# A change to a kernel

A Trainium2 kernel in Tile for eight cores. Each change is traced through the code before it is run; then its result is given, and at the end why.

## The inputs

From the reference program:

~~~python
D_MODEL = 4096
BATCH = 1
SEQ = 256
DEPTH = 1
CHUNK = 64
WINDOW = 128
WIN_CHUNKS = WINDOW // CHUNK
ATTN_HEAD_DIM = 128
ATTN_Q_HEADS = D_MODEL // 256
ATTN_KV_HEADS = ATTN_Q_HEADS // 4
ATTN_WIDTH = ATTN_Q_HEADS * ATTN_HEAD_DIM
KV_WIDTH = ATTN_KV_HEADS * ATTN_HEAD_DIM
HGRN_HEADS = D_MODEL // 256
HGRN_EXPAND = 128
HGRN_HEAD_V = 128
HGRN_WIDTH = HGRN_HEADS * HGRN_EXPAND
HGRN_V_WIDTH = HGRN_HEADS * HGRN_HEAD_V
SPLITS = (ATTN_WIDTH, KV_WIDTH, KV_WIDTH, ATTN_WIDTH,
          HGRN_WIDTH, HGRN_WIDTH, HGRN_V_WIDTH, HGRN_V_WIDTH,
          D_MODEL, D_MODEL)
N_IN = int(sum(SPLITS))
SPLIT_POINTS = tuple(int(p) for p in np.cumsum(SPLITS)[:-1])
EPS = 1e-6
kernel_name = "hybrid_swa_sink_hgrn2_gated_merge"
_drawn_inputs = setup_float32
def setup_float32(seed: int = 0) -> dict:
    key = jax.random.key(0)
    ks = jax.random.split(key, 10)
    f32 = jnp.float32
    x = jax.random.normal(ks[0], (BATCH, SEQ, D_MODEL), f32)
    norm_gain = 1.0 + 0.02 * jax.random.normal(ks[1], (DEPTH, D_MODEL), f32)
    w_in = jax.random.normal(ks[2], (DEPTH, D_MODEL, N_IN), f32) * D_MODEL ** -0.5
    attn_sinks = 0.5 * jax.random.normal(ks[3], (DEPTH, ATTN_Q_HEADS), f32)
    lb_logits = jax.random.normal(ks[4], (DEPTH + 1, HGRN_WIDTH), f32)
    hgrn_norm_gain = 1.0 + 0.02 * jax.random.normal(ks[5], (DEPTH, HGRN_V_WIDTH), f32)
    w_up_attn = jax.random.normal(ks[6], (DEPTH, ATTN_WIDTH, D_MODEL), f32) * ATTN_WIDTH ** -0.5
    w_up_hgrn = jax.random.normal(ks[7], (DEPTH, HGRN_V_WIDTH, D_MODEL), f32) * HGRN_V_WIDTH ** -0.5
    w_out = jax.random.normal(ks[8], (DEPTH, D_MODEL, D_MODEL), f32) * D_MODEL ** -0.5
    final_norm_gain = 1.0 + 0.02 * jax.random.normal(ks[9], (D_MODEL,), f32)
    return {"x": x, "norm_gain": norm_gain, "w_in": w_in, "attn_sinks": attn_sinks,
            "lb_logits": lb_logits, "hgrn_norm_gain": hgrn_norm_gain,
            "w_up_attn": w_up_attn, "w_up_hgrn": w_up_hgrn, "w_out": w_out,
            "final_norm_gain": final_norm_gain}
def setup_float32(seed=0):
    import zlib
    import numpy as np
    out = dict(_drawn_inputs(seed))
    spreads = {}
    factors = {'norm_gain': 5.871, 'attn_sinks': 8.0, 'hgrn_norm_gain': 8.0, 'final_norm_gain': 2.81}
    for name, (base, spread) in spreads.items():
        noise = np.random.default_rng([zlib.crc32(name.encode()), seed]).standard_normal(out[name].shape)
        drawn = base * np.exp(spread * noise) if base else spread * noise
        out[name] = __import__('jax').numpy.asarray(drawn.astype(out[name].dtype))
    for name, factor in factors.items():
        out[name] = (out[name] * factor).astype(out[name].dtype)
    return out
def setup_inputs():
    return {k: jnp.asarray(v).astype(jnp.bfloat16) for k, v in setup_float32(0).items()}
~~~

## The kernel

This version passes the check below.

~~~python
import numpy as np
import concourse.bass as bass
from concourse import mybir
from concourse.masks import make_identity
from concourse.libnrt import PhysicalAddress, get_dma_mask_from_physical, logical_to_physical_core_id
BF = mybir.dt.bfloat16
F32 = mybir.dt.float32
U8 = mybir.dt.uint8
ALU = mybir.AluOpType
ACT = mybir.ActivationFunctionType
AX = mybir.AxisListType
C8 = ("core_a", "core_b", "hbm")
EPS = 1e-6
SCALE = 128 ** -0.5
LEVELS = [64, 32, 16, 8, 4, 2, 1]
def input_shard_spec():
    return {
        "attn_sinks": (None, C8),
        "lb_logits": (None, C8),
        "hgrn_norm_gain": (None, C8),
        "w_up_attn": (None, None, C8),
        "w_up_hgrn": (None, None, C8),
    }
def _level_masks():
    s = np.arange(128)[:, None]
    t = np.arange(128)[None, :]
    m = np.zeros((128, len(LEVELS) + 2, 64), np.uint8)
    for i, h in enumerate(LEVELS):
        right = (np.arange(128) // h) % 2 == 1
        m[:, i] = ((s // (2 * h) == t // (2 * h)) & ((s // h) % 2 == 0))[:, right]
    m[:, len(LEVELS):] = np.eye(128, dtype=np.uint8).reshape(128, 2, 64)
    return m
def kernel(tc, ins, outs):
    nc = tc.nc
    ET = mybir.EngineType
    SP, VE, SE, TE, PL = ET.SP, ET.DVE, ET.Activation, ET.PE, ET.Pool
    V, S, P, PE, SY = nc.vector, nc.scalar, nc.gpsimd, nc.tensor, nc.sync
    x = ins["x"][0]
    w_in = ins["w_in"][0]
    out = outs[0][0]
    pid = SY.partition_id()
    pidv = V.partition_id()
    masks_d = nc.inline_tensor(_level_masks(), name="masks_d")
    G8 = [list(range(8))]
    with (
        tc.sbuf_pool(name="cst", bufs=1) as c,
        tc.sbuf_pool(name="strm", bufs=6) as strm,
        tc.sbuf_pool(name="tmp", bufs=2) as tmp,
        tc.psum_pool(name="pj", bufs=3) as pj,
        tc.psum_pool(name="sm", bufs=3) as smp,
        tc.psum_pool(name="po", bufs=2) as po,
    ):
        ev_kv = c.tile([128, 8, 256], BF, name="ev_kv")
        ev_a = c.tile([128, 8, 512], BF, tag="ev_a", name="ev_a")
        ev_b = c.tile([128, 8, 512], BF, tag="ev_b", name="ev_b")
        ev_y = [c.tile([128, 8, 256], BF, name=f"ev_y{j}") for j in range(4)]
        ev_o = [c.tile([128, 8, n + 2], BF, name=f"ev_o{t}") for t, n in enumerate((512, 262, 262))]
        shared = [ev_kv[:], ev_a[:], ev_b[:]] + [e[:] for e in ev_y] + [e[:] for e in ev_o]
        ones_b = c.tile([128, 128], BF, name="ones_b")
        V.memset(ones_b[:], 1.0)
        prm = c.tile([32, 128], BF, name="prm")
        prm2 = c.tile([6, 128], BF, name="prm2")
        identb = c.tile([128, 128], BF, name="identb")
        xr = c.tile([128, 2, 4096], BF, tag="xr", name="xr")
        xv = x.rearrange("(t p) d -> p t d", p=128)
        make_identity(nc, identb[:])
        wf = [strm.tile([128, 16, 256], BF, tag="w", name=f"wf{i}") for i in range(2)]
        wqb = [strm.tile([128, 16, 256], BF, tag="w", name=f"wqb{i}") for i in range(2)]
        def xload(eng, i):
            eng.dma_start(out=xr[:, :, 512 * i:512 * i + 512], in_=xv[:, :, 512 * i:512 * i + 512])
        def head_load(w, col, k, n):
            SY.dma_start(out=w[k // 16][:, k % 16:k % 16 + n, :], in_=w_in[128 * k:128 * k + 128 * n, bass.ds(pid * 256 + col, 256)].rearrange("(k p) n -> p k n", p=128))
        with tc.manual_schedule(engines={SP, SE}):
            S.dma_start(out=prm[:], in_=ins["norm_gain"][0].rearrange("(k p) -> k p", p=128))
            xload(SY, 0)
            xload(SY, 1)
            xload(S, 2)
            for i in range(8):
                head_load(wf, 7168, 4 * i, 4)
                if i < 7:
                    head_load(wqb, 5120, 4 * i, 4)
                if i < 5:
                    xload(SY, i + 3)
            head_load(wqb, 5120, 28, 2)
            head_load(wqb, 5120, 30, 2)
            S.dma_start(out=prm2[0:4, :], in_=ins["lb_logits"][:, :].rearrange("l (h p) -> (l h) p", p=128))
            S.dma_start(out=prm2[4:6, :], in_=ins["hgrn_norm_gain"][0].rearrange("(h p) -> h p", p=128))
        xres = c.tile([128, 2, 256], BF, name="xres")
        def wload_in(col, ncols, k0, nk, name, parts=1):
            t = strm.tile([128, nk, ncols], BF, tag="w", name=name)
            n = nk // parts
            for i in range(parts):
                k1 = k0 + n * i
                SY.dma_start(out=t[:, n * i:n * i + n, :], in_=w_in[128 * k1:128 * (k1 + n), bass.ds(col, ncols)].rearrange("(k p) n -> p k n", p=128))
            return t
        ones_f = c.tile([128, 128], F32, name="ones_f")
        P.memset(ones_f[:], 1.0)
        epsc = c.tile([128, 2], F32, name="epsc")
        P.memset(epsc[:, 0:1], EPS)
        P.memset(epsc[:, 1:2], 128 * EPS)
        warm = c.tile([128, 2], F32, name="warm")
        S.activation(warm[:], epsc[:], ACT.Sqrt)
        AT = c.tile([128, 4, 128], BF, name="AT")
        P.memset(AT[:], 0.0)
        vmix = c.tile([128, 2, 128], BF, name="vmix")
        P.memset(vmix[:], 0.0)
        masks = c.tile([128, len(LEVELS) + 2, 64], U8, name="masks")
        sinkb = c.tile([128, 2], BF, name="sinkb")
        gainT = c.tile([128, 32], F32, name="gainT")
        ssq = c.tile([128, 2, 4], F32, name="ssq")
        xT = c.tile([128, 32, 256], BF, tag="xT", name="xT")
        fps = [po.tile([128, 256], F32, tag="o", name=f"fps{h}") for h in range(2)]
        def load_gain():
            prm_ps = smp.tile([128, 32], BF, tag="s", name="prm_ps")
            PE.transpose(prm_ps[:], prm[:], identb[0:32, 0:32])
            V.tensor_copy(gainT[:], prm_ps[:])
        prmT = c.tile([128, 6], F32, name="prmT")
        def load_prm2():
            prm2_ps = smp.tile([128, 6], BF, tag="s", name="prm2_ps")
            PE.transpose(prm2_ps[:], prm2[:], identb[0:6, 0:6])
            V.tensor_copy(prmT[:], prm2_ps[:])
        def xt_group(g):
            for half in range(2):
                pt = smp.tile([128, 2, 256], BF, tag="s", name=f"xT_ps{half}")
                k = 4 * g + 2 * half
                for kk in range(2):
                    for t in range(2):
                        PE.transpose(pt[:, kk, 128 * t:128 * t + 128], xr[:, t, 128 * (k + kk):128 * (k + kk) + 128], identb[:])
                for kk in range(2):
                    V.tensor_scalar(xT[:, k + kk, :], pt[:, kk, :], gainT[:, k + kk:k + kk + 1], None, ALU.mult)
            if g % 2:
                for t in range(2):
                    jk = tmp.tile([128, 1024], BF, tag="jk", name="jk", bufs=1)
                    S.activation(jk[:], xr[:, t, 512 * (g - 1):512 * g + 512], ACT.Square, accum_out=ssq[:, t, g // 2:g // 2 + 1])
        qps = [pj.tile([128, 256], F32, tag="p", name=f"qps{h}") for h in range(2)]
        def fq_group(g):
            for w, pss in ((wf, fps), (wqb, qps)):
                for h in range(2):
                    for k in range(4 * g, 4 * g + 4):
                        PE.matmul(pss[h][:], w[k // 16][:, k % 16, 128 * h:128 * h + 128], xT[:, k, :], start=k == 0, stop=k == 31)
        with tc.manual_schedule(engines={TE, VE, SE}):
            warm_ps = smp.tile([128, 128], F32, tag="s", name="warm_ps")
            def warm_up(n):
                for i in range(n):
                    PE.matmul(warm_ps[:], ones_b[:], ones_b[:], start=True, stop=True)
            warm_up(22)
            load_gain()
            for g in range(9):
                if g < 8:
                    xt_group(g)
                if g == 3:
                    load_prm2()
                if g >= 1:
                    fq_group(g - 1)
            ss = c.tile([128, 2], F32, name="ss")
            V.tensor_reduce(ss[:], ssq[:], AX.X, ALU.add)
            rs = c.tile([128, 2], F32, name="rs")
            S.activation(rs[:], ss[:], ACT.Sqrt, bias=epsc[:, 0:1], scale=1.0 / 4096)
            V.reciprocal(rs[:], rs[:])
            dg = c.tile([128, 2, 2, 128], BF, name="dg")
            for t in range(2):
                V.tensor_scalar(dg[:, 0, t, :], identb[:], rs[:, t:t + 1], None, ALU.mult)
                V.scalar_tensor_tensor(dg[:, 1, t, :], identb[:], rs[:, t:t + 1], dg[:, 0, t, :], ALU.mult, ALU.subtract)
            hg = c.tile([128, 2], F32, name="hg")
            V.tensor_scalar(hg[:], prmT[:, 4:6], 128.0 ** 0.5, None, ALU.mult)
            lb = c.tile([128, 2], F32, name="lb")
            V.tensor_tensor(lb[:], prmT[:, 2:4], prmT[:, 0:2], ALU.subtract)
            S.activation(lb[:], lb[:], ACT.Exp)
            V.tensor_scalar(lb[:], lb[:], 1.0, None, ALU.add)
            V.reciprocal(lb[:], lb[:])
            V.tensor_scalar(lb[:], lb[:], 2.0 ** -63, None, ALU.max)
            lc1 = c.tile([128, 2], F32, name="lc1")
            V.tensor_scalar(lc1[:], lb[:], -0.5, 0.5, ALU.mult, ALU.add)
            lc2 = c.tile([128, 2], F32, name="lc2")
            V.tensor_tensor(lc2[:], lb[:], lc1[:], ALU.add)
        RB = c.tile([128, 256], F32, name="RB")
        RBh = c.tile([128, 256], F32, name="RBh")
        def make_rb():
            rb_ps = smp.tile([128, 256], F32, tag="s", name="rb_ps")
            for i in range(2):
                PE.matmul(rb_ps[:], ones_b[:], dg[:, i, :, :].rearrange("p t n -> p (t n)"), start=i == 0, stop=i == 1)
            V.tensor_scalar(RBh[:], rb_ps[:], 0.5, None, ALU.mult)
            V.tensor_copy(RB[:], rb_ps[:])
        def proj_w(w0, w1, col, hooks={}):
            ps = pj.tile([128, 256], F32, tag="p", name="pj_ps")
            for k in range(32):
                if k in hooks:
                    hooks[k]()
                wt, kk = (w0, k) if w1 is None else ((w0, k) if k < 16 else (w1, k - 16))
                PE.matmul(ps[:], wt[:, kk, col:col + 128], xT[:, k, :], start=k == 0, stop=k == 31)
            return ps
        def wpair(col, name, parts=1):
            return [wload_in(col, 256, 0, 16, name + "0", parts), wload_in(col, 256, 16, 16, name + "1", parts)]
        with tc.collective(replica_groups=G8, shared_outs=shared, sems=12) as cc:
            def bcast(dst, src, i):
                n = cc.remote_dma_broadcast_einops(dst, src, remote_sem=cc.sems[i], repeat="R p f -> S p R f")
                cc.wait_inc(cc.sems[i], n, acquire=[dst])
            fg = tmp.tile([128, 2, 256], F32, tag="f2", name="fg", bufs=4)
            kb = c.tile([128, 2, 256], BF, name="kb")
            def f_evac():
                make_rb()
                ft = tmp.tile([128, 2, 256], F32, tag="f2", name="ft", bufs=4)
                for h in range(2):
                    V.tensor_tensor(ft[:, h, :], fps[h][:], RBh[:], ALU.mult)
                    S.activation(ft[:, h, :], ft[:, h, :], ACT.Tanh)
                    V.tensor_scalar(fg[:, h, :], ft[:, h, :], lc1[:, h:h + 1], lc2[:, h:h + 1], ALU.mult, ALU.add)
                    V.tensor_scalar(kb[:, h, :], fg[:, h, :], -1.0, 1.0, ALU.mult, ALU.add)
            def silu_evac(ps, z, r, h):
                V.tensor_tensor(z[:, h, :], ps[:], RBh[:], ALU.mult)
                th = tmp.tile([128, 256], F32, tag="th", name="th")
                S.activation(th[:], z[:, h, :], ACT.Tanh)
                V.scalar_tensor_tensor(r[:, h, :], th[:], 1.0, z[:, h, :], ALU.add, ALU.mult)
            def silu(col, name, dt, parts=1, hooks=({}, {})):
                w = wpair(col, "w" + name, parts)
                r = c.tile([128, 2, 256], dt, name="r" + name)
                z = tmp.tile([128, 2, 256], F32, tag="f2", name="z" + name, bufs=4)
                for h in range(2):
                    silu_evac(proj_w(w[0], w[1], 128 * h, hooks[h]), z, r, h)
                return r
            with tc.manual_schedule(engines={TE}):
                f_evac()
                qb = c.tile([128, 2, 256], BF, name="rqb")
                zq = tmp.tile([128, 2, 256], F32, tag="f2", name="zqb", bufs=4)
                for h in range(2):
                    silu_evac(qps[h], zq, qb, h)
                gl = tmp.tile([128, 2, 256], F32, tag="f2", name="gl", bufs=4)
                S.activation(gl[:], fg[:], ACT.Ln)
                Gc = c.tile([128, 2, 256], F32, name="Gc")
                for h in range(2):
                    V.tensor_tensor_scan(Gc[:, h, :], ones_f[:, 0:1].to_broadcast([128, 256]), gl[:, h, :], 0.0, ALU.mult, ALU.add)
                w = wpair(pid * 256 + 9216, "wi", 2)
                Vh = c.tile([128, 2, 256], BF, name="Vh")
                for t in range(2):
                    ps = pj.tile([128, 256], F32, tag="p", name="pj_ps")
                    for k in range(32):
                        PE.matmul(ps[:], xT[:, k, 128 * t:128 * t + 128], w[k // 16][:, k % 16, :], start=k == 0, stop=k == 31)
                    V.tensor_scalar(Vh[:, t, :], ps[:], rs[:, t:t + 1], None, ALU.mult)
                Gf = Gc[:].rearrange("p h t -> p (h t)")
                kf_ = kb[:].rearrange("p h t -> p (h t)")
                qf_ = qb[:].rearrange("p h t -> p (h t)")
                AXc = c.tile([128, 2, 128], BF, name="AXc")
                osq = c.tile([128, 2, 256], BF, name="osq")
                oun = c.tile([128, 2, 256], F32, name="oun")
                def level(li):
                    h = ([128] + LEVELS + [0])[li]
                    if h:
                        nb = 512 // (2 * h)
                        Gv = Gf.rearrange("p (b u) -> p b u", u=2 * h)
                        D = tmp.tile([128, nb, 2 * h], F32, tag="D", name="D")
                        V.tensor_tensor(D[:], Gv, Gv[:, :, h - 1:h].to_broadcast([128, nb, 2 * h]), ALU.subtract)
                        E = tmp.tile([128, nb, 2 * h], BF, tag="E", name="E")
                        S.activation(E[:, :, h:], D[:, :, h:], ACT.Exp)
                        S.activation(E[:, :, :h], D[:, :, :h], ACT.Exp, scale=-1.0)
                        T = tmp.tile([128, nb, 2 * h], BF, tag="T", name="T", bufs=3)
                        V.tensor_tensor(T[:, :, h:], E[:, :, h:], qf_.rearrange("p (b u) -> p b u", u=2 * h)[:, :, h:], ALU.mult)
                        V.tensor_tensor(T[:, :, :h], E[:, :, :h], kf_.rearrange("p (b u) -> p b u", u=2 * h)[:, :, :h], ALU.mult)
                        L = R = T[:].rearrange("p b u -> p (b u)")
                    else:
                        L, R = kf_, qf_
                    if h == 128:
                        aps = smp.tile([128, 2, 128], F32, tag="s", name="ax_ps")
                        for hd in range(2):
                            PE.matmul(aps[:, hd, :], L[:, 256 * hd:256 * hd + 128], R[:, 256 * hd + 128:256 * hd + 256], start=True, stop=True)
                        V.tensor_copy(AXc[:], aps[:])
                    elif h:
                        nbi = 64 // h
                        aps = smp.tile([128, 4, nbi, h], F32, tag="s", name="al_ps")
                        for i in range(4):
                            PE.matmul(aps[:, i], L[:, 128 * i:128 * i + 128], T[:, nbi * i:nbi * i + nbi, h:], start=True, stop=True)
                        mk = masks[:, li - 1, :].rearrange("p (b u) -> p b u", u=h).unsqueeze(1).to_broadcast([128, 4, nbi, h])
                        V.copy_predicated(AT[:].rearrange("p i (b u) -> p i b u", u=2 * h)[:, :, :, h:], mk, aps[:])
                    else:
                        aps = smp.tile([128, 4, 128], F32, tag="s", name="al_ps")
                        for i in range(4):
                            PE.matmul(aps[:, i, :], L[:, 128 * i:128 * i + 128], R[:, 128 * i:128 * i + 128], start=True, stop=True)
                        mk = masks[:, len(LEVELS):, :].rearrange("p a b -> p (a b)").unsqueeze(1).to_broadcast([128, 4, 128])
                        V.copy_predicated(AT[:], mk, aps[:])
                def h_out():
                    o_ps = smp.tile([128, 2, 256], F32, tag="s", name="o_ps")
                    for hd in range(2):
                        hs = slice(128 * hd, 128 * hd + 128)
                        PE.matmul(o_ps[:, hd, 0:128], Vh[:, 0, hs], AT[:, 2 * hd, :], start=True, stop=True)
                        PE.matmul(o_ps[:, hd, 128:256], Vh[:, 1, hs], AT[:, 2 * hd + 1, :], start=True, stop=False)
                        PE.matmul(o_ps[:, hd, 128:256], Vh[:, 0, hs], AXc[:, hd, :], start=False, stop=True)
                    S.activation(osq[:], o_ps[:], ACT.Square)
                    V.tensor_copy(oun[:], o_ps[:])
                def h_norm():
                    n_ps = smp.tile([128, 512], F32, tag="s", name="n_ps")
                    PE.matmul(n_ps[:], ones_b[:], osq[:].rearrange("p h t -> p (h t)"), start=True, stop=True)
                    rn = tmp.tile([128, 2, 256], F32, tag="f2", name="rn", bufs=4)
                    S.activation(rn[:].rearrange("p h t -> p (h t)"), n_ps[:], ACT.Ln, bias=epsc[:, 1:2])
                    S.activation(rn[:], rn[:], ACT.Exp, scale=-0.5)
                    V.tensor_tensor(oun[:], oun[:], rn[:], ALU.mult)
                wkv = wload_in(pid % 2 * 512 + pid // 2 * 128 + 2048, 128, 0, 32, "wkv")
                SY.dma_start(out=masks[:], in_=masks_d[:, :, :])
                SY.dma_start(out=sinkb[:], in_=ins["attn_sinks"][:, :].to_broadcast([128, 2]))
                kvm = c.tile([128, 256], BF, name="kvm")
                ps = proj_w(wkv, None, 0, {16: lambda: level(0), 24: lambda: level(1)})
                V.tensor_tensor(kvm[:], ps[:], RB[:], ALU.mult)
                bcast(ev_kv[:], kvm[:], 0)
                w = wpair(pid * 256, "wq")
                qa = c.tile([128, 2, 256], BF, name="qa")
                for h in range(2):
                    ps = proj_w(w[0], w[1], 128 * h, {k: (lambda l=2 + 4 * h + n: level(l)) for n, k in enumerate((2, 10, 18, 26) if h == 0 else (4, 14, 24))})
                    V.tensor_tensor(qa[:, h, :], ps[:], RB[:], ALU.mult)
                vt = c.tile([128, 2, 128], BF, name="vt")
                prb = c.tile([128, 4, 128], BF, name="prb")
                pT = c.tile([128, 4, 128], BF, name="pT")
                oa = c.tile([128, 2, 256], F32, name="oa")
                def att1():
                    kv = c.tile([128, 2, 256], BF, name="kv")
                    V.tensor_copy(kv[:], ev_kv[:, bass.ds(pidv // 2 * 2, 2), :])
                    v_ps = smp.tile([128, 2, 128], BF, tag="s", name="v_ps")
                    for t in range(2):
                        PE.transpose(v_ps[:, t, :], kv[:, 1, 128 * t:128 * t + 128], identb[:])
                    V.tensor_copy(vt[:], v_ps[:])
                    V.tensor_copy(vmix[0:64, :, :], v_ps[0:64, :, :])
                    V.tensor_copy(vmix[64:128, 1, :], v_ps[64:128, 0, :])
                    s_ps = smp.tile([128, 4, 128], F32, tag="s", name="s_ps")
                    for hd in range(2):
                        for t in range(2):
                            PE.matmul(s_ps[:, 2 * hd + t, :], qa[:, hd, 128 * t:128 * t + 128], kv[:, 0, 128 * t:128 * t + 128], start=True, stop=True)
                    for hd in range(2):
                        PE.matmul(s_ps[0:64, 2 * hd + 1, 64:128], qa[:, hd, 128:192], kv[:, 0, 64:128], start=True, stop=True)
                    for hd in range(2):
                        V.memset(s_ps[0:64, 2 * hd, 64:128], -1e30)
                    mx = c.tile([128, 4], F32, name="mx")
                    V.tensor_reduce(mx[:], s_ps[:], AX.X, ALU.max)
                    sk = sinkb[:].unsqueeze(2).to_broadcast([128, 2, 2])
                    nm = c.tile([128, 4], F32, name="nm")
                    V.scalar_tensor_tensor(nm[:].rearrange("p (h t) -> p h t", h=2), mx[:].rearrange("p (h t) -> p h t", h=2), SCALE, sk, ALU.mult, ALU.max)
                    V.tensor_scalar(nm[:], nm[:], -1.0, None, ALU.mult)
                    pr = tmp.tile([128, 4, 128], F32, tag="f2", name="pr", bufs=4)
                    den = c.tile([128, 4], F32, name="den")
                    for i in range(4):
                        S.activation(pr[:, i, :], s_ps[:, i, :], ACT.Exp, bias=nm[:, i:i + 1], scale=SCALE, accum_out=den[:, i:i + 1])
                    es = c.tile([128, 4], F32, name="es")
                    V.tensor_tensor(es[:].rearrange("p (h t) -> p h t", h=2), sk, nm[:].rearrange("p (h t) -> p h t", h=2), ALU.add)
                    S.activation(es[:], es[:], ACT.Exp)
                    V.tensor_tensor(den[:], den[:], es[:], ALU.add)
                    V.reciprocal(den[:], den[:])
                    V.tensor_tensor(prb[:], pr[:], den[:].unsqueeze(2).to_broadcast([128, 4, 128]), ALU.mult)
                def att2():
                    pT_ps = smp.tile([128, 4, 128], BF, tag="s", name="pT_ps")
                    for i in range(4):
                        PE.transpose(pT_ps[:, i, :], prb[:, i, :], identb[:])
                    V.tensor_copy(pT[:], pT_ps[:])
                def att3():
                    oa_ps = smp.tile([128, 2, 256], F32, tag="s", name="oa_ps")
                    for hd in range(2):
                        for t in range(2):
                            PE.matmul(oa_ps[:, hd, 128 * t:128 * t + 64], vmix[:, t, :], pT[:, 2 * hd + t, 0:64], start=True, stop=True)
                            PE.matmul(oa_ps[:, hd, 128 * t + 64:128 * t + 128], vt[:, t, :], pT[:, 2 * hd + t, 64:128], start=True, stop=True)
                    V.tensor_copy(oa[:], oa_ps[:])
                za = silu(pid * 256 + 3072, "za", F32, 1, ({2: h_out, 22: h_norm}, {}))
                zb = silu(pid * 256 + 11264, "zb", F32, 1, ({2: att1}, {16: att2}))
                aT = c.tile([128, 512], BF, name="aT")
                def attn_done():
                    att3()
                    V.tensor_tensor(aT[:].rearrange("p (h t) -> p h t", h=2), oa[:], za[:], ALU.mult)
                    bcast(ev_a[:], aT[:], 1)
                bT = c.tile([128, 512], BF, name="bT")
                for hd in range(2):
                    V.scalar_tensor_tensor(bT[:, 256 * hd:256 * hd + 256], zb[:, hd, :], hg[:, hd:hd + 1], oun[:, hd, :], ALU.mult, ALU.mult)
                bcast(ev_b[:], bT[:], 2)
                tg = [c.tile([128, 4, 256], F32, name=f"tg{i}") for i in range(2)]
                for i, base in enumerate((13312, 17408)):
                    for q in range(2):
                        w = wpair(pid * 512 + (base + 256 * q), f"wg{i}{q}")
                        for h in range(2):
                            ps = proj_w(w[0], w[1], 128 * h, {6: attn_done} if i + q + h == 0 else {})
                            V.tensor_tensor(tg[i][:, 2 * q + h, :], ps[:], RBh[:], ALU.mult)
                            S.activation(tg[i][:, 2 * q + h, :], tg[i][:, 2 * q + h, :], ACT.Tanh)
            def mycols(ap):
                return ap.rearrange("p (h n) -> p h n", h=2)[:, :, bass.ds(pid * 256, 256)]
            fgain = c.tile([128, 2, 256], BF, name="fgain")
            SY.dma_start(out=fgain[:], in_=mycols(ins["final_norm_gain"][:].unsqueeze(0)).to_broadcast([128, 2, 256]))
            SY.dma_start(out=xres[:], in_=mycols(xv[:, 0, :]))
            xr2 = c.tile([128, 2, 256], BF, name="xr2")
            fgh = c.tile([128, 256], BF, name="fgh")
            for h in range(2):
                SY.dma_start(out=xr2[64 * h:64 * h + 64, :, :], in_=x[128:256, bass.ds(pid * 256 + 2048 * h, 256)].rearrange("(i t) n -> t i n", i=2))
                V.tensor_scalar(fgh[64 * h:64 * h + 64, :], fgain[64 * h:64 * h + 64, h, :], 0.5, None, ALU.mult)
            V.tensor_scalar(xr2[:], xr2[:], 2.0, None, ALU.mult)
            pair = c.tile([128, 128], BF, name="pair")
            for h in range(2):
                V.tensor_tensor(pair[:, 64 * h:64 * h + 64], identb[:, 0:64], identb[:, 64:128], ALU.add)
            wup = []
            wua = c.tile([128, 2, 8, 512], BF, tag="xr", name="wua")
            for i, nme in enumerate(("w_up_attn", "w_up_hgrn")):
                for q in range(2):
                    t = wua[:, q] if i == 0 else strm.tile([128, 8, 512], BF, tag="w", name=f"wup{i}{q}")
                    SY.dma_start(out=t if i == 0 else t[:], in_=ins[nme][0][1024 * q:1024 * q + 1024, :].rearrange("(k p) n -> p k n", p=128))
                    wup.append(t)
            wo = []
            wov = ins["w_out"][0].rearrange("(r j p) (h n) -> j p r h n", j=4, p=128, h=2)
            wob = c.tile([128, 2, 8, 512], BF, tag="xT", name="wob")
            for j in range(4):
                t = wob[:, j - 2] if j >= 2 else strm.tile([128, 8, 512], BF, tag="w", name=f"wo{j}")
                for h in range(2):
                    SY.dma_start(out=(t if j >= 2 else t[:])[:, :, 256 * h:256 * h + 256], in_=wov[j][:, :, h, bass.ds(pid * 256, 256)])
                wo.append(t)
            for j in range(4):
                pab = []
                for i, ev in enumerate((ev_a, ev_b)):
                    ps = pj.tile([128, 256], F32, tag="p", name="up_ps")
                    for k in range(16):
                        PE.matmul(ps[:], wup[2 * i + k // 8][:, k % 8, 128 * j:128 * j + 128], ev[:, k // 2, 256 * (k % 2):256 * (k % 2) + 256], start=k == 0, stop=k == 15)
                    pab.append(ps)
                t1 = tmp.tile([128, 256], F32, tag="t1", name="t1")
                V.scalar_tensor_tensor(t1[:], tg[0][:, j, :], 1.0, pab[0][:], ALU.add, ALU.mult)
                t2 = tmp.tile([128, 256], F32, tag="t2", name="t2")
                V.scalar_tensor_tensor(t2[:], tg[1][:, j, :], 1.0, pab[1][:], ALU.add, ALU.mult)
                ym = c.tile([128, 256], BF, name=f"ym{j}")
                V.tensor_tensor(ym[:], t1[:], t2[:], ALU.add)
                bcast(ev_y[j][:], ym[:], 3 + j)
            S.activation(warm[:], tg[1][:, 3, 0:2], ACT.Sqrt, bias=epsc[:, 0:1], scale=0.0)
            def to_rank0(*sends):
                for arm in tc.SwitchCoreId([PL]):
                    me = arm.logical % 8
                    first = arm.logical - me
                    phys = [logical_to_physical_core_id(first + r, arm.node_id_4) for r in range(8)]
                    routes = [get_dma_mask_from_physical(p, phys[0]) for p in phys]
                    root = PhysicalAddress.from_phys(phys[0], node_id=arm.node_id_4)
                    for dst, i, c0, c1 in sends:
                        if me:
                            P.memset(dst[:, 1:, c0:c1], 0.0)
                    for dst, i, c0, c1 in sends:
                        if me:
                            cc.remote_dma(dst[:, me, c0:c1], dst[:, 0, c0:c1], remote_sem=cc.sems[i], pid=root.pnc, routing_id=root.rid, dma_engine_mask=routes[me])
                        else:
                            cc.wait_inc(cc.sems[i], sum(bin(m).count("1") for m in routes[1:]), acquire=[dst[:, 1:, c0:c1]])
            for t in (1, 2):
                P.memset(ev_o[t][:, 0, 0:4], 0.0)
                P.memset(ev_o[t][:, 0, 260:264], 0.0)
            st = c.tile([128, 3], F32, name="st")
            ops = {}
            def out_part(i, c0, cn, js):
                if i not in ops:
                    ops[i] = po.tile([128, cn], F32, tag="o", name=f"out_ps{i}")
                for j in js:
                    for r in range(8):
                        PE.matmul(ops[i][:], ev_y[j][:, r, 0:128], wo[j][:, r, c0:c0 + cn], start=j == 0 and r == 0, stop=j == 3 and r == 7)
            def out_full(i):
                c0 = 256 * i
                xn = c.tile([128, 256], F32, name=f"xn{i}")
                V.scalar_tensor_tensor(xn[:], ops[i][:], 0.5, xres[:, i, :], ALU.mult, ALU.add)
                jk = tmp.tile([128, 256], BF, tag="jk", name="jk3", bufs=1)
                with nc.allow_low_precision(reason="the sum is kept in fp32 and rounded once when it is written"):
                    S.activation(jk[:], xn[:], ACT.Square, accum_out=ev_o[0][:, 0, 512 + i:513 + i])
                V.tensor_tensor(ev_o[0][:, 0, c0:c0 + 256], xn[:], fgain[:, i, :], ALU.mult)
                to_rank0((ev_o[0], 7 + i, c0, c0 + 256 + 2 * i))
            def out_half(i, t, c0, cn):
                ps = po.tile([128, cn], F32, tag="o", name=f"out_ps{i}")
                fused = i == 4
                if fused:
                    for h in range(2):
                        PE.matmul(ps[64 * h:64 * h + 64, :], identb[:, 64 * h:64 * h + 64], xr2[:, t - 1, c0:c0 + cn], start=True, stop=False)
                for j in range(4):
                    for r in range(8):
                        for h in range(2):
                            PE.matmul(ps[64 * h:64 * h + 64, :], ev_y[j][:, r, 64 + 64 * t:128 + 64 * t], wo[j][:, r, 256 * h + c0:256 * h + c0 + cn], start=not fused and j == 0 and r == 0, stop=j == 3 and r == 7)
                src = ps
                if not fused:
                    src = c.tile([128, cn], F32, name=f"xn{i}")
                    V.tensor_tensor(src[:], ps[:], xr2[:, t - 1, c0:c0 + cn], ALU.add)
                q = 260 if c0 else 3
                jk = tmp.tile([128, cn], BF, tag="jk", name="jk3", bufs=1)
                with nc.allow_low_precision(reason="the sum is kept in fp32 and rounded once when it is written"):
                    S.activation(jk[:], src[:], ACT.Square, scale=0.5, accum_out=ev_o[t][:, 0, q:q + 1])
                V.tensor_tensor(ev_o[t][:, 0, 4 + c0:4 + c0 + cn], src[:], fgh[:, c0:c0 + cn], ALU.mult)
                return ev_o[t], 7 + i, 4 + c0 if c0 else 0, 264 if c0 else 4 + cn
            def rstd(t, src):
                S.activation(st[:, t:t + 1], src, ACT.Sqrt, bias=epsc[:, 0:1], scale=1.0 / 4096)
                V.reciprocal(st[:, t:t + 1], st[:, t:t + 1])
            def finish0():
                V.tensor_reduce(st[:, 0:1], ev_o[0][:, :, 512:514], AX.XY, ALU.add)
                rstd(0, st[:, 0:1])
                ob = c.tile([128, 2, 8, 256], BF, tag="ev_a", name="ob0")
                for h in range(2):
                    V.tensor_scalar(ob[:, h, :, :], ev_o[0][:, :, 256 * h:256 * h + 256], st[:, 0:1], None, ALU.mult)
                    (S if h else SY).dma_start(out=out[0:128, 2048 * h:2048 * h + 2048], in_=ob[:, h, :, :].rearrange("p r n -> p (r n)"))
            tots = {}
            def total(t, q, start, stop):
                if start:
                    tots[t] = smp.tile([128, 1], F32, tag="s", name=f"tot{t}")
                for r in range(8):
                    PE.matmul(tots[t][:], pair[:], ev_o[t][:, r, q:q + 1], start=start and r == 0, stop=stop and r == 7)
            def finish(t):
                rstd(t, tots[t][:])
                ob = c.tile([128, 8, 256], BF, tag=f"tg{t - 1}", name=f"ob{t}")
                dst = out[64 + 64 * t:128 + 64 * t, :].rearrange("t (h n) -> h t n", h=2)
                for eng, r0, r1 in ((SY, 0, 4), (SY if t == 1 else S, 4, 8)):
                    V.tensor_scalar(ob[:, r0:r1, :], ev_o[t][:, r0:r1, 4:260], st[:, t:t + 1], None, ALU.mult)
                    eng.dma_start(out=dst[:, :, 256 * r0:256 * r1], in_=ob[:, r0:r1, :].rearrange("p r n -> p (r n)"))
            with tc.manual_schedule(engines={TE, VE, SE, SP}):
                out_part(0, 0, 256, (0, 1, 2))
                out_part(1, 256, 256, (0,))
                out_part(0, 0, 256, (3,))
                out_full(0)
                out_part(1, 256, 256, (1, 2, 3))
                out_full(1)
                finish0()
                to_rank0(out_half(2, 1, 0, 256))
                to_rank0(out_half(3, 2, 0, 192), out_half(4, 2, 192, 64))
                total(1, 3, True, True)
                finish(1)
                total(2, 3, True, False)
                total(2, 260, False, True)
                finish(2)
~~~

## The check

Each version is built for the chip and then run in the instruction-level simulator with its race detector on. The run must end, and the outputs must be finite and agree with the reference within bounds. A version can fail by a data race, a semaphore race, a deadlock, NaN or inf, wrong values, a read of memory that it has not written, or a refusal by the build. The simulator fills memory that was never written with NaN and refuses most reads of bytes that still belong to an earlier tile. Tile gives a tile its slot at its first write; tiles of one tag take their slots in the order in which the code first writes them, while other ready work may be reordered; a deadlock over slots is found when the kernel is built. The race detector takes semaphore waits and drains, with what follows from them, as order. Queue order serves between TensorE's matmuls and transposes, except in the row-tile case below; on another engine it does not order a compute instruction's write after an earlier compute instruction's read, whatever the distance. It also counts as data races, when nothing orders them, two engines on one PSUM bank and 32-partition quadrant, reads included; two matmuls from different row tiles of one tiling mode into one bank and quadrant; and two Pool instructions in which different Q7 cores both read or both write the same 16 partitions, the cores being counted from each operand's start partition. A wait on an engine's compute instruction covers its earlier compute instructions. Most reads of SBUF or PSUM bytes last written under another tensor's name are refused, padding included.

## Change 1, to the kernel above

~~~diff
--- before.py
+++ after.py
@@ -61,26 +61,25 @@
         prm = c.tile([32, 128], BF, name="prm")
         prm2 = c.tile([6, 128], BF, name="prm2")
         identb = c.tile([128, 128], BF, name="identb")
-        xr = c.tile([128, 2, 4096], BF, tag="xr", name="xr")
+        xTr = c.tile([128, 32, 256], BF, tag="xr", name="xTr")
         xv = x.rearrange("(t p) d -> p t d", p=128)
         make_identity(nc, identb[:])
         wf = [strm.tile([128, 16, 256], BF, tag="w", name=f"wf{i}") for i in range(2)]
         wqb = [strm.tile([128, 16, 256], BF, tag="w", name=f"wqb{i}") for i in range(2)]
-        def xload(eng, i):
-            eng.dma_start(out=xr[:, :, 512 * i:512 * i + 512], in_=xv[:, :, 512 * i:512 * i + 512])
+        def xload(i):
+            SY.dma_start_transpose(out=xTr[:, 4 * i:4 * i + 4, :], in_=x[:, 512 * i:512 * i + 512])
         def head_load(w, col, k, n):
             SY.dma_start(out=w[k // 16][:, k % 16:k % 16 + n, :], in_=w_in[128 * k:128 * k + 128 * n, bass.ds(pid * 256 + col, 256)].rearrange("(k p) n -> p k n", p=128))
         with tc.manual_schedule(engines={SP, SE}):
             S.dma_start(out=prm[:], in_=ins["norm_gain"][0].rearrange("(k p) -> k p", p=128))
-            xload(SY, 0)
-            xload(SY, 1)
-            xload(S, 2)
+            xload(0)
+            xload(1)
             for i in range(8):
                 head_load(wf, 7168, 4 * i, 4)
                 if i < 7:
                     head_load(wqb, 5120, 4 * i, 4)
-                if i < 5:
-                    xload(SY, i + 3)
+                if i < 6:
+                    xload(i + 2)
             head_load(wqb, 5120, 28, 2)
             head_load(wqb, 5120, 30, 2)
             S.dma_start(out=prm2[0:4, :], in_=ins["lb_logits"][:, :].rearrange("l (h p) -> (l h) p", p=128))
@@ -107,7 +106,7 @@
         masks = c.tile([128, len(LEVELS) + 2, 64], U8, name="masks")
         sinkb = c.tile([128, 2], BF, name="sinkb")
         gainT = c.tile([128, 32], F32, name="gainT")
-        ssq = c.tile([128, 2, 4], F32, name="ssq")
+        acc = c.tile([128, 256], F32, name="acc")
         xT = c.tile([128, 32, 256], BF, tag="xT", name="xT")
         fps = [po.tile([128, 256], F32, tag="o", name=f"fps{h}") for h in range(2)]
         def load_gain():
@@ -119,19 +118,19 @@
             prm2_ps = smp.tile([128, 6], BF, tag="s", name="prm2_ps")
             PE.transpose(prm2_ps[:], prm2[:], identb[0:6, 0:6])
             V.tensor_copy(prmT[:], prm2_ps[:])
-        def xt_group(g):
-            for half in range(2):
-                pt = smp.tile([128, 2, 256], BF, tag="s", name=f"xT_ps{half}")
-                k = 4 * g + 2 * half
-                for kk in range(2):
-                    for t in range(2):
-                        PE.transpose(pt[:, kk, 128 * t:128 * t + 128], xr[:, t, 128 * (k + kk):128 * (k + kk) + 128], identb[:])
-                for kk in range(2):
-                    V.tensor_scalar(xT[:, k + kk, :], pt[:, kk, :], gainT[:, k + kk:k + kk + 1], None, ALU.mult)
-            if g % 2:
-                for t in range(2):
-                    jk = tmp.tile([128, 1024], BF, tag="jk", name="jk", bufs=1)
-                    S.activation(jk[:], xr[:, t, 512 * (g - 1):512 * g + 512], ACT.Square, accum_out=ssq[:, t, g // 2:g // 2 + 1])
+        def x_group(g):
+            k = 4 * g
+            for kk in range(k, k + 4):
+                V.tensor_scalar(xT[:, kk, :], xTr[:, kk, :], gainT[:, kk:kk + 1], None, ALU.mult)
+            sq = tmp.tile([128, 4, 256], BF, tag="sq", name="sq")
+            S.activation(sq[:], xTr[:, k:k + 4, :], ACT.Square)
+            s2 = tmp.tile([128, 2, 256], F32, tag="f2", name="s2", bufs=4)
+            V.tensor_tensor(s2[:], sq[:, 0:2, :], sq[:, 2:4, :], ALU.add)
+            if g == 0:
+                V.tensor_tensor(acc[:], s2[:, 0, :], s2[:, 1, :], ALU.add)
+            else:
+                for i in range(2):
+                    V.tensor_tensor(acc[:], acc[:], s2[:, i, :], ALU.add)
         qps = [pj.tile([128, 256], F32, tag="p", name=f"qps{h}") for h in range(2)]
         def fq_group(g):
             for w, pss in ((wf, fps), (wqb, qps)):
@@ -143,19 +142,22 @@
             def warm_up(n):
                 for i in range(n):
                     PE.matmul(warm_ps[:], ones_b[:], ones_b[:], start=True, stop=True)
-            warm_up(22)
+            warm_up(20)
             load_gain()
+            warm_up(20)
+            ss_ps = smp.tile([128, 2], F32, tag="s", name="ss_ps")
             for g in range(9):
                 if g < 8:
-                    xt_group(g)
+                    x_group(g)
                 if g == 3:
                     load_prm2()
                 if g >= 1:
+                    if g == 8:
+                        for t in range(2):
+                            PE.matmul(ss_ps[:, t:t + 1], acc[:, 128 * t:128 * t + 128], ones_f[:, 0:1], start=True, stop=True)
                     fq_group(g - 1)
-            ss = c.tile([128, 2], F32, name="ss")
-            V.tensor_reduce(ss[:], ssq[:], AX.X, ALU.add)
             rs = c.tile([128, 2], F32, name="rs")
-            S.activation(rs[:], ss[:], ACT.Sqrt, bias=epsc[:, 0:1], scale=1.0 / 4096)
+            S.activation(rs[:], ss_ps[:], ACT.Sqrt, bias=epsc[:, 0:1], scale=1.0 / 4096)
             V.reciprocal(rs[:], rs[:])
             dg = c.tile([128, 2, 2, 128], BF, name="dg")
             for t in range(2):
@@ -291,18 +293,18 @@
                     S.activation(rn[:].rearrange("p h t -> p (h t)"), n_ps[:], ACT.Ln, bias=epsc[:, 1:2])
                     S.activation(rn[:], rn[:], ACT.Exp, scale=-0.5)
                     V.tensor_tensor(oun[:], oun[:], rn[:], ALU.mult)
-                wkv = wload_in(pid % 2 * 512 + pid // 2 * 128 + 2048, 128, 0, 32, "wkv")
+                w = wpair(pid * 256, "wq")
                 SY.dma_start(out=masks[:], in_=masks_d[:, :, :])
                 SY.dma_start(out=sinkb[:], in_=ins["attn_sinks"][:, :].to_broadcast([128, 2]))
+                qa = c.tile([128, 2, 256], BF, name="qa")
+                for h in range(2):
+                    ps = proj_w(w[0], w[1], 128 * h, {k: (lambda l=3 * h + n: level(l)) for n, k in enumerate((8, 18, 28) if h == 0 else (6, 16, 26))})
+                    V.tensor_tensor(qa[:, h, :], ps[:], RB[:], ALU.mult)
+                wkv = wload_in(pid % 2 * 512 + pid // 2 * 128 + 2048, 128, 0, 32, "wkv")
                 kvm = c.tile([128, 256], BF, name="kvm")
-                ps = proj_w(wkv, None, 0, {16: lambda: level(0), 24: lambda: level(1)})
+                ps = proj_w(wkv, None, 0, {4: lambda: level(6), 14: lambda: level(7), 24: lambda: level(8)})
                 V.tensor_tensor(kvm[:], ps[:], RB[:], ALU.mult)
                 bcast(ev_kv[:], kvm[:], 0)
-                w = wpair(pid * 256, "wq")
-                qa = c.tile([128, 2, 256], BF, name="qa")
-                for h in range(2):
-                    ps = proj_w(w[0], w[1], 128 * h, {k: (lambda l=2 + 4 * h + n: level(l)) for n, k in enumerate((2, 10, 18, 26) if h == 0 else (4, 14, 24))})
-                    V.tensor_tensor(qa[:, h, :], ps[:], RB[:], ALU.mult)
                 vt = c.tile([128, 2, 128], BF, name="vt")
                 prb = c.tile([128, 4, 128], BF, name="prb")
                 pT = c.tile([128, 4, 128], BF, name="pT")
~~~

### Trace

1. The hunks in order.
 - Head: `xr` [128,2,4096] becomes `xTr` [128,32,256], same tag "xr". Eight `SY.dma_start_transpose` calls replace eight plain loads, and the ACT-queue load goes.
 - Constants: `ssq` is replaced by `acc` [128,256] F32.
 - `xt_group` becomes `x_group`: no PE transposes, no "s" PSUM tiles. New tmp tag "sq" has two slots, and `s2` goes into tag "f2".
 - Second manual block: warm-ups 20+20, new `ss_ps` [128,2] F32 in tag "s", two fp32 matmuls at g=8, `rs` read from PSUM. `ss` goes.
 - Collective block: q projection before kv, with the nine levels spread again.

2. Transposed load. `out=xTr[:, 4 * i:4 * i + 4, :], in_=x[:, 512 * i:512 * i + 512]`: the source is [256,512] bf16 in DRAM, the target [128,4,256] bf16 in SBUF, so 131072 elements on each side. The needed layout is xTr[p,k,t] = x[t,128k+p], the natural split of the 512 transposed rows into 4 blocks of 128. The Trainium skill (DMA: Bandwidth & Descriptors) asks for HWDGE, a 2-byte dtype, an SBUF destination, a partition dim that is a multiple of 16 and 32-byte alignment. SP, bf16, 256 rows or 128 partitions, and offsets of 2048·i bytes meet them. The builder's exact rule for a three-dimensional out is not printed; the shapes are consistent with the block layout.
 - Coverage: xload(0), xload(1), then i=0 gives 2, i=3 gives 5, i=5 gives 7. Blocks 0..7 are each loaded once, so all 32 k are written.

3. Can the transposes corrupt one another or hang with remote writes? The same skill page warns about two transposing streams and about transposes beside remote writes. All eight are on SP, hence one stream, beside ordinary DMAs, which the page permits. A core's first data send is `bcast(ev_kv[:], kvm[:], 0)`. Even if a fast core's write arrived at a slow core that is still transposing, the slow core would not be sending then, because its own send depends on its own transposes. The cycle condition of transposing while both sending and receiving is not met.

4. `x_group` values. For g=0, k=0..3: `xT[:, kk, :]` = xTr times gainT[:, kk]. The gain belongs to feature 128·kk+p, which lies on partition p as before. `load_gain` writes gainT earlier in the VE order. `sq` is [128,4,256] BF; `s2` adds blocks 0,1 to blocks 2,3, giving [128,2,256] F32. At g=0 acc is written whole as s2[:,0]+s2[:,1]. At g=3 (k=12..15) and g=7 (k=28..31) both halves are added, so acc[p,t] = sum over k of x². No read of acc precedes its g=0 write. The bf16 rounding of squares averages over 4096 terms into one norm and is small. No accum_out is narrow here, so no low-precision allowance is involved.
 - The chained V adds on acc are same-engine read-after-writes, which VectorE's drain does not make safe; acc is a tile, and Tile generates the semaphores for its dependencies.

5. Slots in this group. "sq" has two: S at g=2 waits for V's s2 of g=0. V reaches s2(0) after tensor_scalars 0..3 and S's Square(0), neither of which needs S at g=2. "f2" has four: s2 of g=4 takes the slot of g=0, read only by earlier V adds. By `f_evac` every s2 has had its last reader in earlier V code, so ft, fg, zqb and gl find slots. No cycle.

6. The sum of squares. `PE.matmul(ss_ps[:, t:t + 1], acc[:, 128 * t:128 * t + 128], ones_f[:, 0:1], start=True, stop=True)`: lhsT [128,128] F32, rhs [128,1] F32, out [128,1] F32. Both operands are fp32, and fp32 matmul loads its own weights. Output m is the sum over p of acc[p,128t+m], the total for token 128t+m on partition m, matching the old ss[:,t].
 - Does the second start=True damage column 0? It clears the bank's written bits but not its data (PSUM page of the Trainium skill). Column 0 is a finished group and nothing accumulates there later. Both columns are written before the ACT read.
 - `ones_f` is written by `P.memset` over all 128 columns before the block.

7. Order in the manual block: could PE wait on V while V waits on PE? At g=8 PE order is ss_ps matmuls, then fq_group(7). acc's last write is in x_group(7), emitted at g=7. V in x_group needs only DMA, ACT and gainT. At g=3 V's `load_prm2` copy waits for a PE transpose that precedes fq_group(2), whose xT inputs V wrote earlier. This closes.
 - "s" slots: first writes are warm_ps, prm_ps, prm2_ps, ss_ps, although `ss_ps` is created before prm2_ps; the first write decides. The second warm-up keeps warm_ps alive beyond prm_ps, and three slots hold warm_ps, prm_ps and prm2_ps. ss_ps comes after warm_ps and prm_ps are done. rb_ps follows.
 - Bank clashes: ss_ps has a bank of its own while fps and qps lie in "o" and "p". The ACT read waits for both matmuls.

8. Space, in bytes per partition, for the earlier version.
 - ev tiles 53536; through xres 71968; through vmix, masks, xT and dg 92480; RB pair, kb, qb, Gc, Vh, AXc, osq, oun 103232; kvm through oa 109376; kv, the small softmax tiles, rza, rzb, aT, bT 116672; tg 124864; fgain through pair 127680; ym 129728; xn and st 133600.
 - strm 6×8192 = 49152, giving 182752.
 - tmp: f2 8192, D 4096, E 2048, T 3072, th 2048, t1 and t2 4096, jk 2048 = 25600, giving 208352.
 - Change: acc +1024, sq +4096, jk 2048 to 512 is −1536, ssq and ss −64: +3520, hence 211872. Usable is about 208 KiB, so about 1,000 bytes remain. It fits, narrowly; an unlisted reserve would matter.

9. Tag "xr" later: `wua` is 2·8·512 = 8192 bf16, the size of xTr. Its first write waits for xTr's readers, V tensor_scalar and ACT Square. No line after the change still reads `xr`, `ssq` or `ss`; `xres` and `xr2` read x from DRAM.

10. Reordered projections. h=0 hooks 8,18,28 give levels 0,1,2; h=1 hooks 6,16,26 give 3,4,5; kv hooks 4,14,24 give 6,7,8. All nine of `[128] + LEVELS + [0]` run once, and the default argument fixes l. masks is loaded before level(1), its first reader. AXc comes from level 0, and AT is complete after level 8, before `h_out` at za k=2.
 - strm order: wf0, wf1, wqb0, wqb1, wi0, wi1, wq0, wq1, wkv, za... The seventh takes the slot of wf0, freed by fq_group. PE consumes wi, wq, wkv, za in load order, so no slot cycle.
 - `bcast` 0 is later, but att1, its reader, is in zb at k=2, after the whole of za. Sem index 0 stays unique, and the `acquire=[dst]` wait still stands before the read of ev_kv. qa is ready before att1.

11. Weighing. No ordering or arithmetic fault was found. Remaining doubts are the builder's acceptance of the three-dimensional transpose destination and the margin of about 1,000 bytes. The riskiest new access is PE's read of `acc`, closed by x_group(7) standing before the g=8 matmuls and by Tile's dependency. The forecast is a pass, with a build refusal as the main alternative.

Verdict before the run: it passes the check (chance of passing: 77 in 100).

### Result

The version passed the check.

## Why change 1 passed

A near version read memory that it had not written, or went out of bounds:

~~~text
concourse.bass_interp.WorkerFailure: Worker process crashed during simulation: 1 (exit code 1), 2 (exit code 1), 3 (exit code 1), 4 (exit code 1), 5 (exit code 1), 6 (exit code 1), 7 (exit code 1), 8 (exit code 1)
Worker 1 raised RuntimeError: Attempt to read data for sbuf tensor masks_183 (id: 31) accessed memory that's uninitialized
(The other workers' errors are in this exception's `raised`, and on stderr.)
~~~

From that version to this one:

~~~diff
--- before.py
+++ after.py
@@ -295,4 +295,6 @@
                     V.tensor_tensor(oun[:], oun[:], rn[:], ALU.mult)
                 w = wpair(pid * 256, "wq")
+                SY.dma_start(out=masks[:], in_=masks_d[:, :, :])
+                SY.dma_start(out=sinkb[:], in_=ins["attn_sinks"][:, :].to_broadcast([128, 2]))
                 qa = c.tile([128, 2, 256], BF, name="qa")
                 for h in range(2):
@@ -300,6 +302,4 @@
                     V.tensor_tensor(qa[:, h, :], ps[:], RB[:], ALU.mult)
                 wkv = wload_in(pid % 2 * 512 + pid // 2 * 128 + 2048, 128, 0, 32, "wkv")
-                SY.dma_start(out=masks[:], in_=masks_d[:, :, :])
-                SY.dma_start(out=sinkb[:], in_=ins["attn_sinks"][:, :].to_broadcast([128, 2]))
                 kvm = c.tile([128, 256], BF, name="kvm")
                 ps = proj_w(wkv, None, 0, {4: lambda: level(6), 14: lambda: level(7), 24: lambda: level(8)})
~~~

The easiest break is the read of `masks`, because the change moves the first mask-reading level. Levels 0 to 5 now run from hooks inside the q loop, and level(1), fired at k=18 for h=0, reads `masks` in `V.copy_predicated`. What keeps this right is `SY.dma_start(out=masks[:], in_=masks_d[:, :, :])` standing between `w = wpair(pid * 256, "wq")` and that loop.

The near version issues that load after the loop, beside `wkv`. Five mask reads, levels 1 to 5, then come earlier in the code than the only write of `masks`. Tile takes its dependencies from the accesses in the order the code makes them, so those reads had no write to wait for, and the load could only be held behind them. The shown worker's message names the tensor: `masks_183` "accessed memory that's uninitialized". Level 1 is likely the first such read; the message does not name the instruction. The rule comes from the check's text and the message: a version can fail by a read of memory that it has not written.

In the kernel before the change, kv came first and its hooks ran levels 0 and 1 after the mask load, so the same two lines after `wkv` were early enough. `sinkb` moves too, but its readers sit in `att1`, later in either version.

The trace in hindsight. Step 10 decided it: "masks is loaded before level(1), its first reader" is the line that separates the pass from the near failure.

One detail of step 10 is false, without effect on the verdict: `head_load` writes `wf[0]`, `wqb[0]`, `wf[1]`, `wqb[1]` in that order, so by first write the "w" slots go to wf0, wqb0, wf1, wqb1, not to wf0, wf1, wqb0, wqb1. The first is still wf0, the seventh still wq0, and the four head tiles are all freed by `fq_group`, so no cycle arises. The sums of step 8 recount to 208352, then +3520, giving 211872, about 1,000 bytes below the usable space of about 208 KiB.

Step 2 rested on the builder's unprinted rule for a three-dimensional transpose destination, and step 8 on the exact usable limit; the run settles both for this build. Step 3's argument about transposes and remote writes follows the skill's working model; signals that the collective may send by itself are not printed, and a simulator pass settles nothing about that on a chip (not run).

To carry over. When projections that carry work in hooks are reordered, find the first hook that reads each loaded constant, and check that the load is issued in the code before the loop that fires that hook.
